# A change to a kernel

A Trainium2 kernel in Tile for eight cores. Each change is traced through the code before it is run; then its result is given, and at the end why.

## The inputs

From the reference program:

~~~python
D_MODEL = 1024
BATCH = 1
SEQ = 512
DEPTH = 2
HEAD_DIM = 64
A_HEADS = 8
A_Q_RANK = 256
A_KV_RANK = 128
A_NOPE_DIM = 64
A_ROPE_DIM = 32
A_V_DIM = 64
B_HEADS = 8
B_BRANCHES = ((128, 1), (512, 4), (2048, 16))
C_HEADS = 16
GRID_W = 64
NA_ROWS = 8
NA_COLS = 16
NA_COL_BLOCK = 16
NA_BAND = NA_COL_BLOCK + NA_COLS
D_FF = -(-8 * D_MODEL // (3 * 256)) * 256
ROPE_THETA = 10000.0
EPS = 1e-6
Q_BLOCK = 128
NEG_INF = -1e30
N_EVEN = (DEPTH + 1) // 2
N_ODD = DEPTH // 2
EVEN_IN_COLS = A_Q_RANK + A_KV_RANK + A_ROPE_DIM + 3 * B_HEADS * HEAD_DIM
EVEN_OUT_ROWS = A_HEADS * A_V_DIM + B_HEADS * HEAD_DIM
ODD_WIDTH = C_HEADS * HEAD_DIM
kernel_name = "hybrid_mla_dilated_neighbourhood_encoder"
_drawn_inputs = setup_float32
def setup_float32(seed: int = 0) -> dict:
    key = jax.random.key(0)
    ks = jax.random.split(key, 20)
    f32 = jnp.float32
    def w(k, shape, fan_in):
        return jax.random.normal(k, shape, f32) * fan_in ** -0.5
    def gain(k, shape):
        return 1.0 + 0.05 * jax.random.normal(k, shape, f32)
    return {
        "x": jax.random.normal(ks[0], (BATCH, SEQ, D_MODEL), f32),
        "ev_norm": gain(ks[1], (N_EVEN, D_MODEL)),
        "ev_w_in": w(ks[2], (N_EVEN, D_MODEL, EVEN_IN_COLS), D_MODEL),
        "ev_q_norm": gain(ks[3], (N_EVEN, A_Q_RANK)),
        "ev_w_q_up": w(ks[4], (N_EVEN, A_Q_RANK, A_HEADS * (A_NOPE_DIM + A_ROPE_DIM)), A_Q_RANK),
        "ev_kv_norm": gain(ks[5], (N_EVEN, A_KV_RANK)),
        "ev_w_kv_up": w(ks[6], (N_EVEN, A_KV_RANK, A_HEADS * (A_NOPE_DIM + A_V_DIM)), A_KV_RANK),
        "ev_w_out": w(ks[7], (N_EVEN, EVEN_OUT_ROWS, D_MODEL), EVEN_OUT_ROWS),
        "od_norm": gain(ks[8], (N_ODD, D_MODEL)),
        "od_w_qkv": w(ks[9], (N_ODD, D_MODEL, 3 * ODD_WIDTH), D_MODEL),
        "od_rpb": 0.02 * jax.random.normal(ks[10], (N_ODD, C_HEADS, 2 * NA_ROWS - 1, 2 * NA_COLS - 1), f32),
        "od_w_out": w(ks[11], (N_ODD, ODD_WIDTH, D_MODEL), ODD_WIDTH),
        "ffn_norm": gain(ks[12], (DEPTH, D_MODEL)),
        "ffn_w_gate": w(ks[13], (DEPTH, D_MODEL, D_FF), D_MODEL),
        "ffn_w_up": w(ks[14], (DEPTH, D_MODEL, D_FF), D_MODEL),
        "ffn_w_down": w(ks[15], (DEPTH, D_FF, D_MODEL), D_FF),
        "final_norm": gain(ks[16], (D_MODEL,)),
    }
def setup_float32(seed=0):
    import zlib
    import numpy as np
    out = dict(_drawn_inputs(seed))
    spreads = {}
    factors = {'ev_norm': 4.368,
     'ev_q_norm': 8.0,
     'ev_kv_norm': 6.103,
     'od_norm': 4.986,
     'od_rpb': 21.808}
    for name, (base, spread) in spreads.items():
        noise = np.random.default_rng([zlib.crc32(name.encode()), seed]).standard_normal(out[name].shape)
        drawn = base * np.exp(spread * noise) if base else spread * noise
        out[name] = __import__('jax').numpy.asarray(drawn.astype(out[name].dtype))
    for name, factor in factors.items():
        out[name] = (out[name] * factor).astype(out[name].dtype)
    return out
def setup_inputs():
    return {k: jnp.asarray(v).astype(jnp.bfloat16) for k, v in setup_float32(0).items()}
~~~

## The kernel

This version passes the check below. Parts that the changes do not touch are left out, as marked.

~~~python
import numpy as np
import ml_dtypes
import concourse.bass as bass
from concourse import mybir
BF = mybir.dt.bfloat16
F32 = mybir.dt.float32
F16 = mybir.dt.float16
AF = mybir.ActivationFunctionType
OP = mybir.AluOpType
AX = mybir.AxisListType
GROUPS = [list(range(8))]
CORES = ("core_a", "core_b", "hbm")
NEG = -1e30
EPS = 1e-6
def input_shard_spec():
    return {
        "x": (None, CORES, None),
        "ev_w_q_up": (None, None, CORES),
        "ev_w_kv_up": (None, None, CORES),
        "ev_w_out": (None, None, CORES),
        "od_norm": (None, CORES),
        "od_rpb": (None, CORES, None, None),
# ... lines 23 to 25 left out
        "ffn_w_up": (None, None, CORES),
        "ffn_w_down": (None, CORES, None),
    }
EARLY = set("xo idf gev gev32 wl g4 rtok wd rt pdf wq wkv tq dm xcol junk xT xg hT lw lat kp pks lg latT wdh wdl cr t1 t2 "
            "qs ks kl km qm m1 m2 va0 va1".split())
LATE = set("wqkv wo2 wg1 wu1 dn1 gfin qo ko vo h2 h3 hrb hr2".split())
def _bf(a):
    return np.ascontiguousarray(np.asarray(a, np.float32).astype(ml_dtypes.bfloat16))
# ... lines 34 to 36 left out
    def rope(dim):
        inv = np.float32(10000.0) ** (-np.arange(0, dim, 2, dtype=np.float32) / np.float32(dim))
        ang = t[:, None].astype(np.float32) * inv[None, :].astype(np.float32)
        return np.cos(ang), np.sin(ang)
# ... lines 41 to 43 left out
    rt = np.zeros((128, 2, 512), np.float32)
# ... lines 45 to 47 left out
    tq = np.ones((128, 512), np.float32)
# ... lines 49 to 51 left out
    rtok = np.concatenate([ca, sa], axis=1).astype(np.float32)
    dd = np.abs(pos[:, None] - t[None, :])
    mult = (dd <= 64).astype(int) + ((dd % 4 == 0) & (dd <= 256)) + (dd % 16 == 0)
# ... lines 55 to 63 left out
    dm = lv[mult].reshape(4, 128, 512).transpose(1, 0, 2)
# ... lines 65 to 67 left out
    def nb(j, lo, hi):
        qc = 16 * j + qi[:, None]
        kc = 16 * j + kcol[None, lo:hi]
        st = np.clip(qc - 8, 0, 48)
        return np.where((kc >= st) & (kc < st + 16), 0.0, NEG)
# ... lines 73 to 79 left out
    sel = np.zeros((128, 32), np.float32)
# ... lines 81 to 85 left out
def kernel(tc, ins, outs):
    nc = tc.nc
    ET = mybir.EngineType
    with tc.manual_schedule(engines={ET.PE, ET.Activation, ET.DVE, ET.Pool, ET.SP}):
        _body(tc, ins, outs)
def _body(tc, ins, outs):
# ... lines 92 to 95 left out
    with tc.sbuf_pool(name="sb", bufs=1) as P, tc.sbuf_pool(name="wk", bufs=2) as W, \
# ... lines 97 to 99 left out
        pwarm = PW.tile([128, 512], F32, name="pwarm")
        early_cm = tc.sbuf_pool(name="early", bufs=1)
        EP = early_cm.__enter__()
        late = []
        def T(shape, dt, name):
            pool = EP if name in EARLY else late[0] if name in LATE else P
            return pool.tile(shape, dt, name=name)
        def ps(shape=(128, 512), dt=F32):
            return PP.tile(list(shape), dt, name="psa")
        queue = []
        sync_dep = mybir.DependencyInfo(mybir.DependencyClass.Sync, mybir.DependencyReason.DATA)
        def load(out, src):
            queue.append((out, src))
        def feed(n, after=None):
            for out, src in queue[:n]:
                d = sp.dma_start(out=out, in_=src)
                if after is not None:
                    tc.add_manual_dep(d.ins, after.ins.name, sync_dep, reason="pace the loads")
            del queue[:n]
        win = ins["ev_w_in"][0]
        xo = T([64, 1024], BF, "xo")
# ... lines 121 to 123 left out
        ident = ident_t[:]
        gev = T([128, 8], BF, "gev")
        sp.dma_start(out=gev[:], in_=ins["ev_norm"][0].rearrange("(k p) -> p k", p=128))
        wl = T([128, 8, 416], BF, "wl")
# ... lines 128 to 131 left out
        scr = nc.dram_tensor("rpb_pad", [2, 544], BF)
        g.memset(rp[:], 0.0)
        sp.dma_start(out=rp[:, 16:16 + 465], in_=ins["od_rpb"][0].rearrange("h a b -> h (a b)"))
        pid = sp.partition_id()
        g4 = T([128, 4], BF, "g4")
        ones_t = T([128, 128], BF, "ones")
        ones = ones_t[:]
        mhalf = T([128, 2], F32, "mhalf")
# ... lines 140 to 151 left out
        def keep_warm(n):
            for i in range(n):
                pe.matmul(pwarm[:], lhsT=warm[:, 0:128], rhs=warm[:], start=True, stop=True)
# ... lines 155 to 158 left out
        idf = T([128, 128], F32, "idf")
        v.tensor_copy(idf[:], ident)
        gev32 = T([128, 8], F32, "gev32")
# ... lines 162 to 164 left out
        km = T([128, 512], F16, "km")
        qm = T([128, 512], F16, "qm")
# ... lines 167 to 170 left out
        wd = T([128, 8, 3, 64], BF, "wd")
# ... lines 172 to 176 left out
        rtok = T([64, 32], F32, "rtok")
        load(rtok[:], rtok_d[bass.ds(pid * 64, 64), :])
        rt = T([128, 2, 512], F16, "rt")
        load(rt[:], rt_d[:, :, :])
        pdf = T([128, 128], F32, "pdf")
        load(pdf[:], pd_d[:, :])
        dm = T([128, 4, 512], BF, "dm")
        load(dm[:], dm_d[:, :, :])
        wq = T([128, 2, 128], BF, "wq")
        load(wq[:, :, 0:96], ins["ev_w_q_up"][0].rearrange("(k p) n -> p k n", p=128))
        wkv = T([128, 128], BF, "wkv")
        load(wkv[:], ins["ev_w_kv_up"][0])
        tq = T([128, 512], F16, "tq")
# ... lines 190 to 207 left out
        rev, sel = cst[:, 0:128], cst[:, 128:160]
        pair = T([128, 128], F32, "pair")
        def load_ffn(l):
            wg = T([128, 8, 352], BF, f"wg{l}")
            wu = T([128, 8, 352], BF, f"wu{l}")
            dn = T([128, 3, 1024], BF, f"dn{l}")
            gi = ins["ffn_w_gate"][l].rearrange("(k p) n -> p k n", p=128)
            ui = ins["ffn_w_up"][l].rearrange("(k p) n -> p k n", p=128)
            for k in range(0, 8, 4):
                load(wg[:, k:k + 4], gi[:, k:k + 4])
                load(wu[:, k:k + 4], ui[:, k:k + 4])
            for i, (a, b) in enumerate(((0, 128), (128, 256), (256, 352))):
                load(dn[0:b - a, i], ins["ffn_w_down"][l, a:b])
            return wg, wu, dn
        ffn_w = [load_ffn(0)]
        x_all = T([128, 8, 512], BF, "x_all")
        lat_all = T([128, 4, 2, 512], F16, "lat_all")
        rs_all = T([2, 512], BF, "rs_all")
        o_all = [[T([128, 8, 256], F16, f"o_all{l}{h}") for h in range(2)] for l in range(2)]
        h_all = [[T([128, 8, 256], BF, f"h_all{l}{h}") for h in range(2)] for l in range(3)]
        ss_all = [[T([8, 256], F32, f"ss_all{l}{h}") for h in range(2)] for l in range(3)]
        rx = [T([128, 8, 256], BF, f"rx{h}") for h in range(2)]
        hres_rx = T([128, 8, 4, 16], BF, "hres_rx")
        fx = [t[:].rearrange("p r f -> p (r f)").rearrange("p (b f) -> p b f", b=2) for t in rx]
        yv = x_all[:].rearrange("p k t -> p (k t)").rearrange("p (b f) -> p b f", b=4)
        y_all = [yv[:, b] for b in range(4)]
        shared = [x_all, lat_all, rs_all] + [b for l in (o_all, h_all, ss_all) for pr in l for b in pr] + rx + [hres_rx]
        with tc.collective(replica_groups=GROUPS, shared_outs=[b[:] for b in shared], sems=48) as cc:
            free_sems = list(cc.sems)
            def xchg(dst, src, **kw):
                sem = free_sems.pop()
                dst = dst if isinstance(dst, bass.AP) else dst[:]
                inc = cc.remote_dma_broadcast_einops(dst, src, remote_sem=sem, **kw)
                cc.wait_inc(sem, inc, acquire=[dst])
            def rsq(out, ms, tmp):
                v.tensor_scalar(tmp, ms, EPS, None, OP.add)
                n, c = out.shape
                g.tensor_tensor(out, tmp, mhalf[0:n, 0:c], OP.pow)
            def split(hi, lo, f):
                s.copy(hi, f)
                v.tensor_tensor(lo, f, hi, OP.subtract)
            def by_col(a):
                return a.rearrange("p (r c) -> p c r", r=8)
            def cols(a):
                return a.rearrange("p (c r) -> p c r", r=8)
# ... lines 253 to 297 left out
            g.tensor_tensor(kp[:, 1], pk, rtok[:, 16:32].unsqueeze(1).to_broadcast([64, 2, 16]), OP.mult)
            g.tensor_tensor(lat[:, 448:464], kp[:, 0, 0], kp[:, 1, 1], OP.subtract)
            g.tensor_tensor(lat[:, 464:480], kp[:, 0, 1], kp[:, 1, 0], OP.add)
            v.tensor_scalar(lat[:, 256:384], lf[:, 256:384], st1[:, 3:4], st0[:, 2:3], OP.mult, OP.mult)
            v.tensor_scalar(lat[:, 0:256], lf[:, 0:256], st1[:, 2:3], st0[:, 2:3], OP.mult, OP.mult)
            wdh = T([128, 8, 192], F16, "wdh")
            wdv2 = wd[:].rearrange("p k t n -> p k (t n)")
            for k in range(5):
                s.activation(wdh[:, k], wdv2[:, k], AF.Copy, scale=gev32[:, k:k + 1])
            v.tensor_tensor(wdh[:, 5:8], wdv2[:, 5:8], gev[:, 5:8].unsqueeze(2).to_broadcast([128, 3, 192]), OP.mult)
            pt2 = ps((128, 4, 64))
            for k in range(4):
                pe.transpose(pt2[:, k, :], lat[:, k * 128:(k + 1) * 128], idf[0:64, 0:64])
# ... lines 311 to 315 left out
            xres = T([128, 512], BF, "xres")
            sp.dma_start(out=xres[:], in_=x_all[:, bass.ds(pid, 1), :].rearrange("p a t -> p (a t)"))
            va = [T([128, 4, 64], F16, f"va{i}") for i in range(2)]
            cr = T([128, 2, 512], F32, "cr")
            rc0 = T([128, 4], F32, "rc0")
            t1 = T([128, 512], F32, "t1")
            t2 = T([128, 512], F32, "t2")
            prs = ps()
            pe.matmul(prs[:], lhsT=ones[0:2], rhs=rs_all[:], start=True, stop=True)
            for i in (1, 0):
                v.tensor_tensor(cr[:, i], rt[:, i], prs[:], OP.mult)
            prc = ps((128, 4))
            for b in range(4):
                pe.matmul(prc[:, b:b + 1], lhsT=rs_all[:, b * 128:(b + 1) * 128], rhs=ones[0:2, 0:1], start=True, stop=True)
            pv = ps((128, 4, 64))
            halves = [slice(0, 256), slice(256, 512)]
            pq = []
            def dil_v(blocks):
                for b in blocks:
                    for k in range(8):
                        mm = pe.matmul(pv[:, b, :], lhsT=x_all[:, k, b * 128:(b + 1) * 128], rhs=wdh[:, k, 128:192],
                                       start=(k == 0), stop=(k == 7))
                return mm
            for c in halves:
                pqk = ps((128, 256))
                for k in range(8):
                    pe.matmul(pqk[:], lhsT=wdh[:, k, 0:128], rhs=x_all[:, k, c], start=(k == 0), stop=(k == 7))
                pq.append(pqk)
            for c, pqk in zip(halves, pq):
                v.tensor_tensor(t2[:, c], pqk[:], cr[:, 1, c], OP.mult)
                v.tensor_tensor(t1[:, c], pqk[:], cr[:, 0, c], OP.mult)
            for i, c in enumerate(halves):
                pr = ps((128, 256))
                pe.matmul(pr[:], lhsT=pdf[:], rhs=t2[:, c], start=True, stop=True)
# ... lines 350 to 352 left out
                v.tensor_copy(qs[0:64].rearrange("p (c r) -> p c r", r=8)[:, :, 4 * i:4 * i + 4],
                              t1[0:64, c].rearrange("p (r c) -> p c r", r=4))
            feed(11, mm)
            v.tensor_copy(rc0[:], prc[:])
            v.tensor_tensor(va[1][:], pv[:], rc0[:].unsqueeze(2).to_broadcast([128, 4, 64]), OP.mult)
            def blk(j):
                return slice((j % 2) * 128, (j % 2) * 128 + 128)
            class Unit:
                def __init__(self, score, n, po, values, done=None):
                    self.score, self.n, self.po, self.values, self.done = score, n, po, values, done
                def a(self):
                    self.p = ps()[:, 0:self.n]
                    self.score(self.p)
                def b(self):
                    self.m = A.tile([128, 2], F32, name="mx")
                    v.tensor_reduce(self.m[:, 0:1], self.p, AX.X, OP.max, negate=True)
                    self.e = A.tile([128, 512], F16, name="e")
                    s.activation(self.e[:, 0:self.n], self.p, AF.Exp, bias=self.m[:, 0:1], accum_out=self.m[:, 1:2])
                def c(self, on_act):
                    nk = self.n // 128
                    pt = ps((128, 4, 128), F16)
                    for c in range(nk):
                        pe.transpose(pt[:, c], self.e[:, c * 128:(c + 1) * 128], id16)
                    self.et = A.tile([128, 4, 128], F16, name="et")
                    if on_act:
                        s.copy(self.et[:, 0:nk], pt[:, 0:nk])
                    else:
                        v.tensor_copy(self.et[:, 0:nk], pt[:, 0:nk])
                def d(self):
                    nk = self.n // 128
                    rc = A.tile([128, 1], F32, name="rc")
                    v.reciprocal(rc[:], self.m[:, 1:2])
                    pv = PO.tile([128, 64], F32, name="po")
                    for c in range(nk):
                        pe.matmul(pv[:], lhsT=self.et[:, c], rhs=self.values(c), start=(c == 0), stop=(c == nk - 1))
                    v.tensor_scalar(self.po, pv[:], rc[:], None, OP.mult)
            def pipeline(units, extra=(), warm=0):
                extra = dict(extra)
                n = len(units)
                at = lambda t: units[t] if 0 <= t < n else None
                for t in range(n + 4):
                    if at(t - 1):
                        at(t - 1).b()
                    if at(t):
                        at(t).a()
                        keep_warm(warm)
                    elif t < n + 3:
                        keep_warm(2)
                    if at(t - 2):
                        at(t - 2).c((t - 2) % 3 != 2)
                    if at(t - 3):
                        at(t - 3).d()
                    if at(t - 4) and at(t - 4).done:
                        at(t - 4).done()
                    if t in extra:
                        extra[t]()
            def finish_o(l, j, on):
                pt = ps((128, 128), F16)
                pe.transpose(pt[:], on, id16)
                oT = A.tile([128, 128], F16, name="oT")
                s.copy(oT[:], pt[:])
                xchg(o_all[l][j // 2][:, :, blk(j)], oT[:], repeat="R p f -> S p R f")
            on0 = [T([128, 128], F16, f"on{j}") for j in range(4)]
            def dil(j):
                def score(p):
                    q = slice(j * 128, (j + 1) * 128)
                    pe.matmul(p, lhsT=qs[:, q], rhs=ks[:], start=True, stop=False)
                    pe.matmul(p, lhsT=ident, rhs=dm[:, j], start=False, stop=True)
                return Unit(score, 512, on0[j][:, 64:128], lambda c: va[1][:, c])
            def mla(j):
                def score(p):
                    q = slice(j * 128, (j + 1) * 128)
                    pe.matmul(p, lhsT=qm[:, q], rhs=km[:], start=True, stop=True)
                return Unit(score, 512, on0[j][:, 0:64], lambda c: va[0][:, c], lambda: finish_o(0, j, on0[j][:]))
            m1 = T([96, 512], F32, "m1")
            m2 = T([96, 512], F32, "m2")
            mla_p = []
            def mla_qk():
                pkm = ps()
                for i in range(2):
                    pe.matmul(pkm[0:64], lhsT=wkv[:, 0:64], rhs=lat_all[:, 2, i, :], start=(i == 0), stop=(i == 1))
                g.tensor_scalar(wq[:, :, 96:112], wq[:, :, 80:96], -1.0, None, OP.mult)
                g.tensor_copy(wq[:, :, 112:128], wq[:, :, 64:80])
                g.tensor_tensor(km[64:96], lat_all[64:96, 3, 0], lat_all[64:96, 3, 1], OP.add)
                pqm = ps()
                for k in range(2):
                    for i in range(2):
                        pe.matmul(pqm[:], lhsT=wq[:, k, :], rhs=lat_all[:, k, i, :], start=(k + i == 0), stop=(k + i == 2))
                mla_p.extend((pkm, pqm))
            def mla_q():
                pkm, pqm = mla_p
                v.tensor_tensor(m1[64:96], pqm[64:96], tq[64:96], OP.mult)
                v.tensor_tensor(m2[64:96], pqm[96:128], tq[96:128], OP.mult)
                s.copy(km[0:64], pkm[0:64])
                s.activation(cols(qm[0:64]), by_col(pqm[0:64]), AF.Copy, scale=96.0 ** -0.5)
                v.tensor_tensor(cols(qm[64:96]), by_col(m1[64:96]), by_col(m2[64:96]), OP.add)
            def mla_v():
                pvm = ps((128, 4, 64))
                for b in range(4):
                    for i in range(2):
                        pe.matmul(pvm[:, b, :], lhsT=lat_all[:, 2, i, b * 128:(b + 1) * 128], rhs=wkv[:, 64:128], start=(i == 0), stop=(i == 1))
                s.copy(va[0][:], pvm[:])
            hres = T([128, 512], F32, "hres0")
            gf32 = T([128, 4], F32, "gf32")
            def residual():
                s.copy(cols(hres[:]), by_col(xres[:]))
                v.tensor_copy(gf32[:, 0:3], gf[:, 0:3])
            squares = {}
            def send_h(l, j, hf):
                js = slice(j * 128, j * 128 + 128)
                hb = A.tile([128, 128], BF, name="hb")
                v.tensor_scalar(hb[:], hf[:, js], gf32[:, l:l + 1], None, OP.mult)
                xchg(h_all[l][j // 2][:, :, blk(j)], hb[:], repeat="R p f -> S p R f")
                if j % 2:
                    sq = W.tile([128, 256], BF, name="sq")
                    s.activation(sq[:], hf[:, j * 128 - 128:j * 128 + 128], AF.Square)
                    squares[l, j // 2] = sq
            def send_ss(l, hh):
                pss = ps((1, 256))
                pe.matmul(pss[:], lhsT=ones[:, 0:1], rhs=squares[l, hh][:], start=True, stop=True)
                sr = W.tile([1, 256], F32, name="sr")
                s.copy(sr[:], pss[:])
                xchg(ss_all[l][hh], sr[:], repeat="R p f -> S (R p) f")
            def out_proj(l, j, w, hin, hout):
                p = ps((128, 128))
                for r in range(8):
                    pe.matmul(p[:], lhsT=w[:, r, :], rhs=o_all[l][j // 2][:, r, blk(j)], start=(r == 0), stop=(r == 7))
                js = slice(j * 128, j * 128 + 128)
                v.tensor_tensor(hout[:, js], p[:], hin[:, js], OP.add)
                send_h(2 * l, j, hout)
            def rstd_row(l, hh, rcol=None):
                pc = ps((128, 2))
                for b in range(2):
                    pe.matmul(pc[:, b:b + 1], lhsT=ss_all[l][hh][:, b * 128:(b + 1) * 128], rhs=inv1k[:], start=True, stop=True)
                if rcol is None:
                    rcol = W.tile([128, 2], F32, name="rcolw")[:]
                tm = W.tile([128, 2], F32, name="tm")
                rsq(rcol, pc[:], tm[:])
                d2 = W.tile([128, 2, 128], F32 if l == 1 else BF, name=f"d2{l % 2}")
                for b in range(2):
                    v.tensor_scalar(d2[:, b], ident, rcol[:, b:b + 1], None, OP.mult)
                return d2
            def rstd_bc(l, d2):
                p = ps((128, 256))
                pe.matmul(p[:], lhsT=ones32[:] if l == 1 else ones, rhs=d2[:], start=True, stop=True)
                r = W.tile([128, 256], F32, name="rstd")
                s.copy(r[:], p[:])
                return r
            bias = T([128, 2, 896], BF, "bias")
            def build_bias(h):
                lowv = toep[:, h, 0:248].rearrange("p (k b) -> p b k", b=31)
                topv = toep[:, h, 31:279].rearrange("p (k b) -> p b k", b=31)
                for lo, b0, b1 in ((0, 0, 48), (384, 16, 48), (640, 0, 32)):
                    for src, c0, c1 in ((lowv[:, b0:31], lo, lo + (31 - b0) * 8), (topv[:, 0:b1 - 31], lo + (31 - b0) * 8, lo + (b1 - b0) * 8)):
                        g.tensor_tensor(
                            bias[:, h, c0:c1].rearrange("p (b k) -> p b k", k=8), src,
                            nm[:, c0:c1].rearrange("p (b k) -> p b k", k=8), OP.add)
            h1 = T([128, 512], F32, "h1")
            def l0_out(j):
                out_proj(0, j, wo, hres, h1)
            pipeline([dil(0), dil(1), dil(2), mla(0), mla(1), dil(3), mla(2), mla(3)],
                     {1: mla_qk, 2: mla_q, 3: mla_v, 4: lambda: build_bias(0), 7: residual, 8: lambda: build_bias(1),
                      10: lambda: l0_out(0), 11: lambda: l0_out(1)})
            early_cm.__exit__(None, None, None)
            late_cm = tc.sbuf_pool(name="late", bufs=1)
# ... lines 518 to 529 left out
            KC = ((0, 128), (128, 256), (256, 352))
            class GateUp:
                def __init__(self, l, hl, hh):
                    self.w, self.h, self.rs, self.wait = ffn_w[l], h_all[hl][hh], (hl, hh), hh == 0
                    self.act = W.tile([128, 3, 256], BF, name="act")
                def mm(self, m, t):
                    a, b = KC[m]
                    for k in range(8):
                        mm = pe.matmul(self.p[m][0:b - a, t], lhsT=self.w[t][:, k, a:b], rhs=self.h[:, k, :], start=(k == 0), stop=(k == 7))
                    return mm
                def step(self, m):
                    if m == 0:
                        self.p = {}
                    self.p[m] = ps((128, 2, 256))
                    feed(1, self.mm(m, 0))
                    late = 1 if self.wait else 0
                    if m == 0 and not self.wait:
                        d2 = rstd_row(*self.rs)
                    if m == 1 and self.wait:
                        self.r = rstd_bc(self.rs[0], self.d2)
                    feed(1, self.mm(m, 1))
                    if m == 0 and not self.wait:
                        self.r = rstd_bc(self.rs[0], d2)
                    if m == 0 and self.wait:
                        self.d2 = rstd_row(*self.rs)
                    for i in range(m + 1):
                        if m >= late and i in self.p:
                            self.evac(i)
                            del self.p[i]
                def evac(self, m):
                    n = KC[m][1] - KC[m][0]
                    p, r, act = self.p[m], self.r, self.act
                    gg = W.tile([128, 256], F32, name="gg")
                    uu = W.tile([128, 256], BF, name="uu")
                    th = W.tile([128, 256], F32, name="th")
                    v.tensor_tensor(gg[0:n], p[0:n, 0], r[0:n], OP.mult)
                    s.activation(th[0:n], gg[0:n], AF.Tanh, scale=0.5)
                    v.scalar_tensor_tensor(uu[0:n], p[0:n, 1], 0.5, r[0:n], OP.mult, OP.mult)
                    sl = W.tile([128, 256], BF, name="sl")
                    v.scalar_tensor_tensor(sl[0:n], th[0:n], 1.0, gg[0:n], OP.add, OP.mult)
                    v.tensor_tensor(act[0:n, m], sl[0:n], uu[0:n], OP.mult)
            def down(j, act):
                part = W.tile([128, 8, 128], BF, name="part")
                for m in range(0, 8, 4):
                    p = ps((128, 4, 128))
                    for t in range(4):
                        for i, (a, b) in enumerate(KC):
                            pe.matmul(p[:, t], lhsT=ffn_w[0][2][0:b - a, i, (m + t) * 128:(m + t + 1) * 128],
                                      rhs=act[0:b - a, i, blk(j)], start=(i == 0), stop=(i == 2))
                    if m == 0:
                        s.copy(part[:, m:m + 4], p[:])
                    else:
                        v.tensor_copy(part[:, m:m + 4], p[:])
                xchg(rx[j // 2][:, :, blk(j)], part[:], rearrange="R p S f -> S p R f")
            def up_stream(j):
                js = slice(j * 128, j * 128 + 128)
                p = ps((128, 128))
                for r in range(8):
                    pe.matmul(p[:], lhsT=ident, rhs=rx[j // 2][:, r, blk(j)], start=(r == 0), stop=(r == 7))
                v.tensor_tensor(h2[:, js], p[:], h1[:, js], OP.add)
                send_h(1, j, h2)
            h2 = T([128, 512], F32, "h2")
            h3 = T([128, 512], F32, "h3")
            keep_warm(2)
            l0_out(2)
            send_ss(0, 0)
            keep_warm(1)
            l0_out(3)
            keep_warm(3)
            qo = T([128, 512], F16, "qo")
            ko = T([128, 512], F16, "ko")
            vo = T([128, 4, 2, 64], F16, "vo")
            rcol = T([128, 4], F32, "rcol")
            qkp = {}
            rr = {}
            def odd_rstd(hh):
                rr[hh] = rstd_row(1, hh, rcol[:, 2 * hh:2 * hh + 2])
            def odd_bc(hh):
                rr[hh] = rstd_bc(1, rr[hh])
            def odd_qk(hh, t):
                if t == 1:
                    qkp[hh] = ps((128, 2, 256))
                for k in range(8):
                    mm = pe.matmul(qkp[hh][:, t], lhsT=wqkv[:, k, t, :], rhs=h_all[1][hh][:, k, :], start=(k == 0), stop=(k == 7))
                feed(1, mm)
            def odd_v(hh):
                pvv = qkp[hh, 2] = ps((128, 2, 128))
                for b in range(2):
                    for k in range(8):
                        mm = pe.matmul(pvv[:, b], lhsT=h_all[1][hh][:, k, b * 128:(b + 1) * 128], rhs=wqkv[:, k, 2, :],
                                       start=(k == 0), stop=(k == 7))
                feed(2, mm)
            def odd_evac(hh):
                cs = slice(hh * 256, hh * 256 + 256)
                p, pvv, r = qkp[hh], qkp[hh, 2], rr[hh]
                v.tensor_tensor(ko[:, cs], p[:, 1], r[:], OP.mult)
                v.scalar_tensor_tensor(qo[:, cs], p[:, 0], 0.125, r[:], OP.mult, OP.mult)
                for b in range(2):
                    bb = 2 * hh + b
                    s.activation(vo[:, bb, :, 0:64], pvv[:, b].rearrange("p (h d) -> p h d", h=2), AF.Copy, scale=rcol[:, bb:bb + 1])
            g0, g1 = GateUp(0, 0, 0), GateUp(0, 0, 1)
            g0.step(0)
            send_ss(0, 1)
            g0.step(1)
            g0.step(2)
            g1.step(0)
            down(0, g0.act)
            down(1, g0.act)
            g1.step(1)
            up_stream(0)
            g1.step(2)
            up_stream(1)
            keep_warm(3)
            send_ss(1, 0)
            down(2, g1.act)
            down(3, g1.act)
            odd_rstd(0)
            win_of = ((0, 2, 384), (0, 3, 0), (1, 3, 0), (2, 2, 640))
            on1 = [T([128, 128], F16, f"on1{j}") for j in range(4)]
            def nbr(j, h):
                w0, nw, bo = win_of[j]
                n = nw * 128
                def score(p):
                    hp = slice(64 * h, 64 * h + 64)
                    pe.matmul(p, lhsT=qo[hp, j * 128:(j + 1) * 128], rhs=ko[hp, w0 * 128:w0 * 128 + n], start=True, stop=False)
                    pe.matmul(p, lhsT=rev, rhs=bias[:, h, bo:bo + n], start=False, stop=True)
                return Unit(score, n, on1[j][:, 64 * h:64 * h + 64], lambda c: vo[:, w0 + c, h],
                            (lambda: finish_o(1, j, on1[j][:])) if h else None)
            odd_qk(0, 1)
            up_stream(2)
            odd_qk(0, 0)
            odd_bc(0)
            up_stream(3)
            odd_v(0)
            odd_evac(0)
            send_ss(1, 1)
            def odd_second():
                keep_warm(2)
                odd_qk(1, 1)
                odd_qk(1, 0)
                odd_rstd(1)
                odd_v(1)
                odd_bc(1)
                odd_evac(1)
            def l1_out(j):
                out_proj(1, j, wo2, h2, h3)
            units = [nbr(j, h) for j in range(4) for h in range(2)]
            pipeline(units[0:2] + [None, None] + units[2:],
                     {2: odd_second, 9: lambda: l1_out(0), 12: lambda: l1_out(1)}, warm=1)
            feed(len(queue))
            hrb = T([128, 4, 8, 16], BF, "hrb")
            keep_warm(2)
            l1_out(2)
            send_ss(2, 0)
            keep_warm(1)
            l1_out(3)
            keep_warm(3)
            g.tensor_copy(hrb[:].rearrange("p b r t -> p (b r t)"), h3[:])
            hr2 = T([128, 8, 4, 16], BF, "hr2")
            g.tensor_copy(hr2[:], hrb[:].rearrange("p b r t -> p r b t"))
            v.tensor_copy(pair[:], cst[:, 160:288])
            def down_tok(bb, act):
                b = bb % 2
                part = W.tile([128, 1024], BF, name="part1")
                for f in range(2):
                    p = ps()
                    for i, (a0, b0) in enumerate(KC):
                        pe.matmul(p[:], lhsT=act[0:b0 - a0, i, b * 128:(b + 1) * 128],
                                  rhs=ffn_w[1][2][0:b0 - a0, i, f * 512:(f + 1) * 512], start=(i == 0), stop=(i == 2))
                    if f == 0:
                        s.copy(part[:, 0:512], p[:])
                    else:
                        v.tensor_copy(part[:, 512:1024], p[:])
                xchg(fx[bb // 2][:, b], part[:], rearrange="R (S p) f -> S (R p) f")
            ov = outs[0][0].rearrange("(r b c) d -> b c r d", r=8, b=4)
            def tail(bb):
                yq = ps((128, 256))
                for q in range(4):
                    qs_ = slice(q * 256, (q + 1) * 256)
                    pe.matmul(yq[32 * q:32 * q + 32], lhsT=sel, rhs=fx[bb // 2][:, bb % 2, qs_], start=True, stop=False)
                    for r in range(2):
                        pe.matmul(yq[32 * q:32 * q + 16, r * 128:(r + 1) * 128], lhsT=hres_rx[:, 2 * q + r, bb, :],
                                  rhs=ident, start=False, stop=(r == 1))
                st = W.tile([128, 4], F32, name="st")
                jk = W.tile([128, 256], BF, name="jk")
                s.activation(jk[:], yq[:], AF.Square, scale=1.0 / 32, accum_out=st[:, 0:1])
                pm = ps((128, 1))
                pe.matmul(pm[:], lhsT=pair[:], rhs=st[:, 0:1], start=True, stop=True)
                rsq(st[:, 2:3], pm[:], st[:, 1:2])
                y = W.tile([128, 256], BF, name="y")
                v.scalar_tensor_tensor(y[:], yq[:], st[:, 2:3], gfin[:], OP.mult, OP.mult)
                sem = free_sems.pop()
                inc = 0
                for q in range(4):
                    inc += cc.remote_dma_broadcast_einops(y_all[bb][:, q * 256:(q + 1) * 256], y[32 * q:32 * q + 16], remote_sem=sem,
                                                          repeat="R p f -> S (R p) f")
                cc.wait_inc(sem, inc, acquire=[y_all[bb]])
                sp.dma_start(out=ov[bb], in_=y_all[bb])
            g0, g1 = GateUp(1, 2, 0), GateUp(1, 2, 1)
            g0.step(0)
            send_ss(2, 1)
            xchg(hres_rx, hr2[:], rearrange="R p S b t -> S p R b t")
            g0.step(1)
            g0.step(2)
            g1.step(0)
            down_tok(0, g0.act)
            down_tok(1, g0.act)
            g1.step(1)
            tail(0)
            g1.step(2)
            tail(1)
            down_tok(2, g1.act)
            down_tok(3, g1.act)
            keep_warm(4)
            tail(2)
            tail(3)
            late_cm.__exit__(None, None, None)
~~~

## The check

Each version is built for the chip and then run in the instruction-level simulator with its race detector on. The run must end, and the outputs must be finite and agree with the reference within bounds. A version can fail by a data race, a semaphore race, a deadlock, NaN or inf, wrong values, a read of memory that it has not written, or a refusal by the build. The simulator fills memory that was never written with NaN and refuses most reads of bytes that still belong to an earlier tile. Tile gives a tile its slot at its first write; tiles of one tag take their slots in the order in which the code first writes them, while other ready work may be reordered; a deadlock over slots is found when the kernel is built.

## Change 1, to the kernel above

~~~diff
--- before.py
+++ after.py
@@ -26,7 +26,7 @@
         "ffn_w_up": (None, None, CORES),
         "ffn_w_down": (None, CORES, None),
     }
-EARLY = set("xo idf gev gev32 wl g4 rtok wd rt pdf wq wkv tq dm xcol junk xT xg hT lw lat kp pks lg latT wdh wdl cr t1 t2 "
+EARLY = set("rsb xo gev gev32 wl g4 rtok wd rt pdf wq wkv tq dm xcol junk xT xg hT lw lat kp pks lg latT wdh wdl cr t1 t2 "
             "qs ks kl km qm m1 m2 va0 va1".split())
 LATE = set("wqkv wo2 wg1 wu1 dn1 gfin qo ko vo h2 h3 hrb hr2".split())
 def _bf(a):
@@ -133,6 +133,7 @@
         g.memset(rp[:], 0.0)
         sp.dma_start(out=rp[:, 16:16 + 465], in_=ins["od_rpb"][0].rearrange("h a b -> h (a b)"))
         pid = sp.partition_id()
+        pid_v = v.partition_id()
         g4 = T([128, 4], BF, "g4")
         ones_t = T([128, 128], BF, "ones")
         ones = ones_t[:]
@@ -227,11 +228,10 @@
         h_all = [[T([128, 8, 256], BF, f"h_all{l}{h}") for h in range(2)] for l in range(3)]
         ss_all = [[T([8, 256], F32, f"ss_all{l}{h}") for h in range(2)] for l in range(3)]
         rx = [T([128, 8, 256], BF, f"rx{h}") for h in range(2)]
-        hres_rx = T([128, 8, 4, 16], BF, "hres_rx")
         fx = [t[:].rearrange("p r f -> p (r f)").rearrange("p (b f) -> p b f", b=2) for t in rx]
         yv = x_all[:].rearrange("p k t -> p (k t)").rearrange("p (b f) -> p b f", b=4)
         y_all = [yv[:, b] for b in range(4)]
-        shared = [x_all, lat_all, rs_all] + [b for l in (o_all, h_all, ss_all) for pr in l for b in pr] + rx + [hres_rx]
+        shared = [x_all, lat_all, rs_all] + [b for l in (o_all, h_all, ss_all) for pr in l for b in pr] + rx
         with tc.collective(replica_groups=GROUPS, shared_outs=[b[:] for b in shared], sems=48) as cc:
             free_sems = list(cc.sems)
             def xchg(dst, src, **kw):
@@ -298,13 +298,29 @@
             g.tensor_tensor(kp[:, 1], pk, rtok[:, 16:32].unsqueeze(1).to_broadcast([64, 2, 16]), OP.mult)
             g.tensor_tensor(lat[:, 448:464], kp[:, 0, 0], kp[:, 1, 1], OP.subtract)
             g.tensor_tensor(lat[:, 464:480], kp[:, 0, 1], kp[:, 1, 0], OP.add)
+            cr = T([128, 2, 512], F32, "cr")
+            rsb = T([128, 512], F32, "rsb")
+            rc0 = T([128, 4], F32, "rc0")
+            wdh = T([128, 8, 192], F16, "wdh")
+            wdv2 = wd[:].rearrange("p k t n -> p k (t n)")
+            def fold(k0, k1):
+                v.tensor_tensor(wdh[:, k0:k1, 0:128], wdv2[:, k0:k1, 0:128],
+                                gev[:, k0:k1].unsqueeze(2).to_broadcast([128, k1 - k0, 128]), OP.mult)
+            fold(0, 4)
+            for k in range(8):
+                s.activation(wdh[:, k, 128:192], wdv2[:, k, 128:192], AF.Copy, scale=gev32[:, k:k + 1])
             v.tensor_scalar(lat[:, 256:384], lf[:, 256:384], st1[:, 3:4], st0[:, 2:3], OP.mult, OP.mult)
             v.tensor_scalar(lat[:, 0:256], lf[:, 0:256], st1[:, 2:3], st0[:, 2:3], OP.mult, OP.mult)
-            wdh = T([128, 8, 192], F16, "wdh")
-            wdv2 = wd[:].rearrange("p k t n -> p k (t n)")
-            for k in range(5):
-                s.activation(wdh[:, k], wdv2[:, k], AF.Copy, scale=gev32[:, k:k + 1])
-            v.tensor_tensor(wdh[:, 5:8], wdv2[:, 5:8], gev[:, 5:8].unsqueeze(2).to_broadcast([128, 3, 192]), OP.mult)
+            prs = ps()
+            pe.matmul(prs[:], lhsT=ones[0:2], rhs=rs_all[:], start=True, stop=True)
+            s.copy(rsb[:], prs[:])
+            g.tensor_tensor(cr[:, 1], rt[:, 1], rsb[:], OP.mult)
+            fold(4, 8)
+            halves = [slice(0, 256), slice(256, 512)]
+            pq = []
+            pqk = ps((128, 256))
+            for k in range(4):
+                pe.matmul(pqk[:], lhsT=wdh[:, k, 0:128], rhs=x_all[:, k, halves[0]], start=(k == 0), stop=False)
             pt2 = ps((128, 4, 64))
             for k in range(4):
                 pe.transpose(pt2[:, k, :], lat[:, k * 128:(k + 1) * 128], idf[0:64, 0:64])
@@ -316,34 +332,27 @@
             xres = T([128, 512], BF, "xres")
             sp.dma_start(out=xres[:], in_=x_all[:, bass.ds(pid, 1), :].rearrange("p a t -> p (a t)"))
             va = [T([128, 4, 64], F16, f"va{i}") for i in range(2)]
-            cr = T([128, 2, 512], F32, "cr")
-            rc0 = T([128, 4], F32, "rc0")
             t1 = T([128, 512], F32, "t1")
             t2 = T([128, 512], F32, "t2")
-            prs = ps()
-            pe.matmul(prs[:], lhsT=ones[0:2], rhs=rs_all[:], start=True, stop=True)
-            for i in (1, 0):
-                v.tensor_tensor(cr[:, i], rt[:, i], prs[:], OP.mult)
-            prc = ps((128, 4))
-            for b in range(4):
-                pe.matmul(prc[:, b:b + 1], lhsT=rs_all[:, b * 128:(b + 1) * 128], rhs=ones[0:2, 0:1], start=True, stop=True)
             pv = ps((128, 4, 64))
-            halves = [slice(0, 256), slice(256, 512)]
-            pq = []
             def dil_v(blocks):
                 for b in blocks:
                     for k in range(8):
                         mm = pe.matmul(pv[:, b, :], lhsT=x_all[:, k, b * 128:(b + 1) * 128], rhs=wdh[:, k, 128:192],
                                        start=(k == 0), stop=(k == 7))
                 return mm
-            for c in halves:
-                pqk = ps((128, 256))
-                for k in range(8):
-                    pe.matmul(pqk[:], lhsT=wdh[:, k, 0:128], rhs=x_all[:, k, c], start=(k == 0), stop=(k == 7))
-                pq.append(pqk)
-            for c, pqk in zip(halves, pq):
-                v.tensor_tensor(t2[:, c], pqk[:], cr[:, 1, c], OP.mult)
-                v.tensor_tensor(t1[:, c], pqk[:], cr[:, 0, c], OP.mult)
+            for k in range(4, 8):
+                pe.matmul(pqk[:], lhsT=wdh[:, k, 0:128], rhs=x_all[:, k, halves[0]], start=False, stop=(k == 7))
+            pq.append(pqk)
+            pqk = ps((128, 256))
+            for k in range(8):
+                pe.matmul(pqk[:], lhsT=wdh[:, k, 0:128], rhs=x_all[:, k, halves[1]], start=(k == 0), stop=(k == 7))
+            pq.append(pqk)
+            v.tensor_tensor(t2[:, halves[0]], pq[0][:], cr[:, 1, halves[0]], OP.mult)
+            v.tensor_tensor(cr[:, 0], rt[:, 0], rsb[:], OP.mult)
+            v.tensor_tensor(t1[:, halves[0]], pq[0][:], cr[:, 0, halves[0]], OP.mult)
+            v.tensor_tensor(t2[:, halves[1]], pq[1][:], cr[:, 1, halves[1]], OP.mult)
+            v.tensor_tensor(t1[:, halves[1]], pq[1][:], cr[:, 0, halves[1]], OP.mult)
             for i, c in enumerate(halves):
                 pr = ps((128, 256))
                 pe.matmul(pr[:], lhsT=pdf[:], rhs=t2[:, c], start=True, stop=True)
@@ -353,6 +362,9 @@
                 v.tensor_copy(qs[0:64].rearrange("p (c r) -> p c r", r=8)[:, :, 4 * i:4 * i + 4],
                               t1[0:64, c].rearrange("p (r c) -> p c r", r=4))
             feed(11, mm)
+            prc = ps((128, 4))
+            for b in range(4):
+                pe.matmul(prc[:, b:b + 1], lhsT=rs_all[:, b * 128:(b + 1) * 128], rhs=ones[0:2, 0:1], start=True, stop=True)
             v.tensor_copy(rc0[:], prc[:])
             v.tensor_tensor(va[1][:], pv[:], rc0[:].unsqueeze(2).to_broadcast([128, 4, 64]), OP.mult)
             def blk(j):
@@ -427,25 +439,27 @@
             m1 = T([96, 512], F32, "m1")
             m2 = T([96, 512], F32, "m2")
             mla_p = []
-            def mla_qk():
-                pkm = ps()
-                for i in range(2):
-                    pe.matmul(pkm[0:64], lhsT=wkv[:, 0:64], rhs=lat_all[:, 2, i, :], start=(i == 0), stop=(i == 1))
-                g.tensor_scalar(wq[:, :, 96:112], wq[:, :, 80:96], -1.0, None, OP.mult)
-                g.tensor_copy(wq[:, :, 112:128], wq[:, :, 64:80])
-                g.tensor_tensor(km[64:96], lat_all[64:96, 3, 0], lat_all[64:96, 3, 1], OP.add)
+            g.tensor_scalar(wq[:, :, 96:112], wq[:, :, 80:96], -1.0, None, OP.mult)
+            g.tensor_copy(wq[:, :, 112:128], wq[:, :, 64:80])
+            def mla_q():
                 pqm = ps()
                 for k in range(2):
                     for i in range(2):
                         pe.matmul(pqm[:], lhsT=wq[:, k, :], rhs=lat_all[:, k, i, :], start=(k + i == 0), stop=(k + i == 2))
-                mla_p.extend((pkm, pqm))
-            def mla_q():
-                pkm, pqm = mla_p
+                mla_p.append(pqm)
+            def mla_k():
+                pqm = mla_p[0]
                 v.tensor_tensor(m1[64:96], pqm[64:96], tq[64:96], OP.mult)
                 v.tensor_tensor(m2[64:96], pqm[96:128], tq[96:128], OP.mult)
+                pkm = ps()
+                for i in range(2):
+                    pe.matmul(pkm[0:64], lhsT=wkv[:, 0:64], rhs=lat_all[:, 2, i, :], start=(i == 0), stop=(i == 1))
+                g.tensor_tensor(km[64:96], lat_all[64:96, 3, 0], lat_all[64:96, 3, 1], OP.add)
+                s.activation(cols(qm[0:64]), by_col(pqm[0:64]), AF.Copy, scale=96.0 ** -0.5)
                 s.copy(km[0:64], pkm[0:64])
-                s.activation(cols(qm[0:64]), by_col(pqm[0:64]), AF.Copy, scale=96.0 ** -0.5)
+            def mla_rot():
                 v.tensor_tensor(cols(qm[64:96]), by_col(m1[64:96]), by_col(m2[64:96]), OP.add)
+                mla_v()
             def mla_v():
                 pvm = ps((128, 4, 64))
                 for b in range(4):
@@ -511,7 +525,7 @@
             def l0_out(j):
                 out_proj(0, j, wo, hres, h1)
             pipeline([dil(0), dil(1), dil(2), mla(0), mla(1), dil(3), mla(2), mla(3)],
-                     {1: mla_qk, 2: mla_q, 3: mla_v, 4: lambda: build_bias(0), 7: residual, 8: lambda: build_bias(1),
+                     {0: mla_q, 1: mla_k, 2: mla_rot, 4: lambda: build_bias(0), 7: residual, 8: lambda: build_bias(1),
                       10: lambda: l0_out(0), 11: lambda: l0_out(1)})
             early_cm.__exit__(None, None, None)
             late_cm = tc.sbuf_pool(name="late", bufs=1)
@@ -530,32 +544,26 @@
             KC = ((0, 128), (128, 256), (256, 352))
             class GateUp:
                 def __init__(self, l, hl, hh):
-                    self.w, self.h, self.rs, self.wait = ffn_w[l], h_all[hl][hh], (hl, hh), hh == 0
+                    self.w, self.h, self.rs, self.p = ffn_w[l], h_all[hl][hh], (hl, hh), {}
                     self.act = W.tile([128, 3, 256], BF, name="act")
                 def mm(self, m, t):
                     a, b = KC[m]
                     for k in range(8):
                         mm = pe.matmul(self.p[m][0:b - a, t], lhsT=self.w[t][:, k, a:b], rhs=self.h[:, k, :], start=(k == 0), stop=(k == 7))
                     return mm
-                def step(self, m):
-                    if m == 0:
-                        self.p = {}
+                def rstd(self):
+                    self.d2 = rstd_row(*self.rs)
+                def bc(self):
+                    self.r = rstd_bc(self.rs[0], self.d2)
+                def gate(self, m):
                     self.p[m] = ps((128, 2, 256))
                     feed(1, self.mm(m, 0))
-                    late = 1 if self.wait else 0
-                    if m == 0 and not self.wait:
-                        d2 = rstd_row(*self.rs)
-                    if m == 1 and self.wait:
-                        self.r = rstd_bc(self.rs[0], self.d2)
+                def up(self, m):
                     feed(1, self.mm(m, 1))
-                    if m == 0 and not self.wait:
-                        self.r = rstd_bc(self.rs[0], d2)
-                    if m == 0 and self.wait:
-                        self.d2 = rstd_row(*self.rs)
-                    for i in range(m + 1):
-                        if m >= late and i in self.p:
-                            self.evac(i)
-                            del self.p[i]
+                def step(self, m):
+                    self.gate(m)
+                    self.up(m)
+                    self.evac(m)
                 def evac(self, m):
                     n = KC[m][1] - KC[m][0]
                     p, r, act = self.p[m], self.r, self.act
@@ -593,9 +601,6 @@
             keep_warm(2)
             l0_out(2)
             send_ss(0, 0)
-            keep_warm(1)
-            l0_out(3)
-            keep_warm(3)
             qo = T([128, 512], F16, "qo")
             ko = T([128, 512], F16, "ko")
             vo = T([128, 4, 2, 64], F16, "vo")
@@ -627,21 +632,33 @@
                 for b in range(2):
                     bb = 2 * hh + b
                     s.activation(vo[:, bb, :, 0:64], pvv[:, b].rearrange("p (h d) -> p h d", h=2), AF.Copy, scale=rcol[:, bb:bb + 1])
+            keep_warm(2)
             g0, g1 = GateUp(0, 0, 0), GateUp(0, 0, 1)
-            g0.step(0)
+            g0.gate(0)
+            l0_out(3)
+            g0.up(0)
+            g0.rstd()
             send_ss(0, 1)
-            g0.step(1)
-            g0.step(2)
+            g0.gate(1)
+            g0.bc()
+            g0.evac(0)
+            g0.up(1)
+            g0.evac(1)
+            g1.rstd()
+            g0.gate(2)
+            g0.up(2)
+            g1.bc()
+            g0.evac(2)
             g1.step(0)
             down(0, g0.act)
             down(1, g0.act)
             g1.step(1)
+            g1.step(2)
             up_stream(0)
-            g1.step(2)
             up_stream(1)
-            keep_warm(3)
+            keep_warm(1)
+            down(2, g1.act)
             send_ss(1, 0)
-            down(2, g1.act)
             down(3, g1.act)
             odd_rstd(0)
             win_of = ((0, 2, 384), (0, 3, 0), (1, 3, 0), (2, 2, 640))
@@ -657,17 +674,17 @@
                             (lambda: finish_o(1, j, on1[j][:])) if h else None)
             odd_qk(0, 1)
             up_stream(2)
+            up_stream(3)
             odd_qk(0, 0)
+            send_ss(1, 1)
             odd_bc(0)
-            up_stream(3)
             odd_v(0)
             odd_evac(0)
-            send_ss(1, 1)
             def odd_second():
-                keep_warm(2)
+                keep_warm(1)
                 odd_qk(1, 1)
+                odd_rstd(1)
                 odd_qk(1, 0)
-                odd_rstd(1)
                 odd_v(1)
                 odd_bc(1)
                 odd_evac(1)
@@ -677,17 +694,16 @@
             pipeline(units[0:2] + [None, None] + units[2:],
                      {2: odd_second, 9: lambda: l1_out(0), 12: lambda: l1_out(1)}, warm=1)
             feed(len(queue))
-            hrb = T([128, 4, 8, 16], BF, "hrb")
             keep_warm(2)
             l1_out(2)
             send_ss(2, 0)
-            keep_warm(1)
-            l1_out(3)
-            keep_warm(3)
-            g.tensor_copy(hrb[:].rearrange("p b r t -> p (b r t)"), h3[:])
-            hr2 = T([128, 8, 4, 16], BF, "hr2")
-            g.tensor_copy(hr2[:], hrb[:].rearrange("p b r t -> p r b t"))
+            keep_warm(2)
             v.tensor_copy(pair[:], cst[:, 160:288])
+            hT3 = [T([128, 128], F32, f"hT3{j}") for j in range(4)]
+            def by_token(j):
+                pt = ps((128, 128))
+                pe.transpose(pt[:], h3[:, j * 128:j * 128 + 128], idf[:])
+                s.copy(hT3[j][:], pt[:])
             def down_tok(bb, act):
                 b = bb % 2
                 part = W.tile([128, 1024], BF, name="part1")
@@ -700,19 +716,22 @@
                         s.copy(part[:, 0:512], p[:])
                     else:
                         v.tensor_copy(part[:, 512:1024], p[:])
+                own = part[:, bass.ds(pid_v * 128, 128)]
+                v.tensor_tensor(own, own, hT3[bb][:], OP.add)
                 xchg(fx[bb // 2][:, b], part[:], rearrange="R (S p) f -> S (R p) f")
             ov = outs[0][0].rearrange("(r b c) d -> b c r d", r=8, b=4)
+            tails = {}
             def tail(bb):
                 yq = ps((128, 256))
                 for q in range(4):
                     qs_ = slice(q * 256, (q + 1) * 256)
-                    pe.matmul(yq[32 * q:32 * q + 32], lhsT=sel, rhs=fx[bb // 2][:, bb % 2, qs_], start=True, stop=False)
-                    for r in range(2):
-                        pe.matmul(yq[32 * q:32 * q + 16, r * 128:(r + 1) * 128], lhsT=hres_rx[:, 2 * q + r, bb, :],
-                                  rhs=ident, start=False, stop=(r == 1))
+                    pe.matmul(yq[32 * q:32 * q + 32], lhsT=sel, rhs=fx[bb // 2][:, bb % 2, qs_], start=True, stop=True)
                 st = W.tile([128, 4], F32, name="st")
                 jk = W.tile([128, 256], BF, name="jk")
                 s.activation(jk[:], yq[:], AF.Square, scale=1.0 / 32, accum_out=st[:, 0:1])
+                tails[bb] = yq, st
+            def tail_out(bb):
+                yq, st = tails[bb]
                 pm = ps((128, 1))
                 pe.matmul(pm[:], lhsT=pair[:], rhs=st[:, 0:1], start=True, stop=True)
                 rsq(st[:, 2:3], pm[:], st[:, 1:2])
@@ -726,21 +745,40 @@
                 cc.wait_inc(sem, inc, acquire=[y_all[bb]])
                 sp.dma_start(out=ov[bb], in_=y_all[bb])
             g0, g1 = GateUp(1, 2, 0), GateUp(1, 2, 1)
-            g0.step(0)
+            g0.gate(0)
+            l1_out(3)
+            g0.up(0)
+            g0.rstd()
             send_ss(2, 1)
-            xchg(hres_rx, hr2[:], rearrange="R p S b t -> S p R b t")
-            g0.step(1)
-            g0.step(2)
+            g0.gate(1)
+            g0.bc()
+            g0.evac(0)
+            g0.up(1)
+            g0.evac(1)
+            g1.rstd()
+            g0.gate(2)
+            g0.up(2)
+            g1.bc()
+            g0.evac(2)
             g1.step(0)
+            by_token(0)
+            by_token(1)
             down_tok(0, g0.act)
             down_tok(1, g0.act)
             g1.step(1)
+            by_token(2)
+            by_token(3)
+            g1.step(2)
             tail(0)
-            g1.step(2)
+            keep_warm(1)
+            down_tok(2, g1.act)
+            tail_out(0)
             tail(1)
-            down_tok(2, g1.act)
             down_tok(3, g1.act)
-            keep_warm(4)
+            tail_out(1)
+            keep_warm(2)
             tail(2)
+            tail_out(2)
             tail(3)
+            tail_out(3)
             late_cm.__exit__(None, None, None)
~~~

### Trace

1. The diff in order.
   - EARLY: `rsb` in, `idf` out. `pid_v = v.partition_id()` is new. `hres_rx` leaves the tile list and `shared`.
   - Prologue: `cr`, `rc0`, `wdh` move up, and `rsb` is new. `fold` on DVE and copies on ACT split `wdh`. `prs` goes through `rsb`, `cr[:, 1]` is made on Pool, and the first half of `pqk` starts before `pt2`.
   - Rest of the prologue: `pqk` k=4..7, the second `pqk`, `cr[:, 0]` on DVE, `prc` later.
   - MLA: the `wq` fixes come before the pipeline; `mla_q`, `mla_k`, `mla_rot` sit at 0, 1, 2.
   - `GateUp` is cut into `rstd`, `bc`, `gate`, `up`, `evac`; both FFN sequences and the odd projections are reordered.
   - Ending: `hrb`, `hr2` and the `hres_rx` exchange go. `hT3` and `by_token` arrive, with a DVE add into `part` at `bass.ds(pid_v * 128, 128)`. `tail` is split in two.

2. Is every `wdh` byte written before it is read? `fold(0, 4)` and `fold(4, 8)` write columns 0:128 for k 0..7. The ACT loop writes columns 128:192 for k 0..7. Together that is 8 x 192, the whole tile. The readers are `wdh[:, k, 0:128]` in `pqk` and 128:192 in `dil_v`. Closed by the two column ranges.

3. Is `prs` legal for Pool? The Trainium skill's PSUM page says GpSimd cannot touch PSUM. The code runs `s.copy(rsb[:], prs[:])` first, and Pool reads `rt[:, 1]` and `rsb`, both SBUF. `rsb` is [128, 512] F32, fully written by the copy. `cr[:, 1]` is written by Pool and read for `t2`; `cr[:, 0]` is written by DVE between the first `t2` and the first `t1`. Each half precedes its first reader.

4. Are `rs_all` and `rt` already written at the earlier reads? The exchange of `rs_all` and the feed that issues `rt` are on omitted lines. The printed part has `rtok`, queued just before `rt`, used above this place. If either producer lay in the omitted lines between `pt2` and `xres`, the moved read would come too soon; nothing printed shows that, so it remains a residual risk.

5. Does the interrupted `pqk` group lose its sum? k=0 has `start=True`, k=1..3 and 4..7 have `start=False`, and only k=7 has `stop=True`. Between them the PE writes `pt2` and perhaps hidden tiles. Two live PSUM tiles do not share a bank, and the skill's PSUM page limits a start's clearing to its own bank and quadrants. The sum survives.

6. Trace MLA. At t=0, `a()` writes the first score and `mla_q` writes `pqm` with four matmuls (start at k+i=0, stop at 2). At t=1 `mla_k` makes `m1`, `m2`, `pkm`, `km[64:96]`, `qm[0:64]`, `km[0:64]`. At t=2 `mla_rot` writes `qm[64:96]` and calls `mla_v` for `va[0]`. The first MLA unit has index 3, so it reads `qm` and `km` at t=3 and `va[0]` at t=6. The `wq` reads come after `feed(11, mm)`, and both Pool writes of 96:128 precede `mla_q`. ACT and DVE both read `pqm`, but Tile orders same-bank accesses. Data order holds.

7. Run the FFN by hand. `g0.gate(0)` reads `h_all[0][0]`, sent by blocks 0 and 1. `l0_out(3)` sends block 3 and makes `squares[0, 1]`; `send_ss(0, 1)` follows it. `g0.rstd` reads `ss_all[0][0]`, sent earlier; `bc` sets `r` before `evac(0)`. `g1.rstd` follows `send_ss(0, 1)`, and `g1.bc` precedes `g1.step(0)`. Layer 1 has the same shape with index 2. `up_stream(1)` precedes `send_ss(1, 0)`; `up_stream(3)` precedes `send_ss(1, 1)`, which precedes `odd_rstd(1)`. No row is read before it is sent.

8. Can `psa` slots lock? First writes are p0, the `out_proj` tile, `pc`, `pss`, p1, then the broadcast tile, while p0 is evacuated only after the broadcast. A strict rotation of five would make the sixth wait for p0. The before version had p0, `pc`, `pss`, p1, broadcast: five. The pool size is on an omitted line. Slots come from a free pool, though, and the `out_proj` tile is free after its DVE add, `pc` after `rsq`, and `pss` after `s.copy`. None of these needs the broadcast, so live tiles are p0, p1 and the broadcast: three. There is no cycle.

9. Do the two-buffer tags hold? `rstd` has g0's r and g1's r live together across `g0.evac(2)`: two. `d20`, `tm` and `rcolw` have two each. `act` has g0 and g1. `st` goes 0, then 1 after `tail_out(0)`, then 2 after `tail_out(1)`. `yq` 0 lives across two `down_tok` banks and `pm`, and ends with `y`. The counts fit.

10. Is the new residual the right number? `h3` is [feature, token], token column b*128 + r*16 + t. `by_token(j)` transposes a 128-column block into [token, feature] F32 through `idf`, which is now in P and so survives `early_cm`. `down_tok(bb)` gives [token, 1024]. Core pid holds features pid*128 onward, as `xres` from `x_all[:, bass.ds(pid, 1), :]` shows. So core 0 adds at 0:128, core 3 at 384:512, core 7 at 896:1024, in range. `sel` sums over R, so each residual enters once. The old path put core 2q+r at columns r*128 of quarter q: the same place. The old copy was already BF, so one rounding of the sum into BF is of the same kind.

11. Who writes what the DVE add reads? ACT fills `part` 0:512, DVE fills 512:1024, and `s.copy` fills `hT3[bb]`. `by_token(0)` and `by_token(1)` precede `down_tok(0)`; `by_token(2)` and `by_token(3)` follow `l1_out(3)` and precede `down_tok(2)`. The register belongs to the Vector engine, both SBUF inputs start at partition 0, and Tile orders the add behind both copies and before the exchange. Same-engine read-after-write, which the skill's VectorE page calls unsafe without a wait, is Tile's to guard.

12. Do peers overwrite live bytes? `fx` aliases `rx`. A peer's layer 1 `down_tok` follows its receipt of every core's `h_all[1]`, which each core sends after the matching `up_stream` read. Removing the `hres_rx` exchange takes its own wait and buffer with it, and no reader of it remains. `sems=48` now serves one exchange fewer.

13. Tail: four `sel` matmuls with `start=True, stop=True` write quadrants 0, 32, 64, 96, so all 128 rows are written before `Square`. Space: `rsb` adds 2 KiB and `hT3` 2 KiB; `hres_rx` frees 1 KiB, `hrb` and `hr2` 1 KiB each. Growth is small and the total cannot be formed.

14. Weighing: no printed line gives a certain fault. The riskiest new access is the register-offset add into `part`, closed by both copies and `by_token` preceding it and by the 896 + 128 = 1024 bound. What remains is the hidden `rs_all` and `rt` producers and the pool size. The forecast is a pass.

Verdict before the run: it passes the check (chance of passing: 77 in 100).

### Result

The version passed the check.

## Why change 1 passed

A near version read memory that it had not written, or went out of bounds:

~~~text
concourse.bass_interp.WorkerFailure: Worker process crashed during simulation: 1 (exit code 1), 2 (exit code 1), 3 (exit code 1), 4 (exit code 1), 5 (exit code 1), 6 (exit code 1), 7 (exit code 1), 8 (exit code 1)
Worker 1 raised RuntimeError: Attempt to read data for sbuf tensor h3_726 (id: 142) accessed memory that's potentially conflicting with
- xg_244 (line 106, id: 66)
- hT_248 (line 106, id: 67)
~~~

From that version to this one:

~~~diff
--- before.py
+++ after.py
@@ -695,4 +695,8 @@
                      {2: odd_second, 9: lambda: l1_out(0), 12: lambda: l1_out(1)}, warm=1)
             feed(len(queue))
+            keep_warm(2)
+            l1_out(2)
+            send_ss(2, 0)
+            keep_warm(2)
             v.tensor_copy(pair[:], cst[:, 160:288])
             hT3 = [T([128, 128], F32, f"hT3{j}") for j in range(4)]
~~~

The easiest place to break is `h3`, which now has a new reader: `by_token(j)` transposes `h3[:, j * 128:j * 128 + 128]`, and `down_tok` adds the result into `part`. `h3` is written only by `v.tensor_tensor(hout[:, js], p[:], hin[:, js], OP.add)` inside `out_proj`, one 128-column block per call. In the passing version blocks 0 and 1 come from the pipeline's extras at 9 and 12, block 2 from the printed `l1_out(2)` and block 3 from `l1_out(3)` after `g0.gate(0)`. All four precede their transposes.

The near version lacks `l1_out(2)` and `send_ss(2, 0)` at this place. Columns 256:384 of `h3` then have no writer in the printed code. `h3` is in LATE, whose pool opens after `early_cm` closes, so its bytes can still belong to early tiles. The message says this: a read of `h3_726` conflicts with `xg_244` and `hT_248`, both EARLY names. The message does not name the reading instruction. The likely reader is the `Square` over `hf[:, j * 128 - 128:j * 128 + 128]` at j = 3, columns 256:512.

The deciding rule comes from the check and the message: most reads of bytes that still belong to an earlier tile are refused, and this one was.

The trace in hindsight. The forecast was right. Step 10 deciding the residual's value, with step 11's ordering, carried it; the writer of block 2, on which the near version failed, was left implicit. Step 11 names `l1_out(3)` before `down_tok(2)` but not `l1_out(2)`, which the change keeps.

Step 9's counts hold: g0's r and g1's r live together across `g0.evac(2)`, and `d20`, `tm` and `rcolw` each get one tile per `rstd_row` call from `GateUp`, two for g0 and g1.

Steps 4 and 8 rested on left-out lines: the producers of `rs_all` and `rt`, and the pool size. The pass settles both for the simulator and the build; the chip is not run.

To carry over. When a change rearranges calls that each write one block of a tile in a reused pool, list the call that writes every block and check that each precedes the first read, above all when a new reader covers the whole tile.
